# A change to a kernel

A Trainium2 kernel in raw Bass. Each change is traced through the code before it is run; then its result is given, and at the end why.

## The inputs

From the reference program:

~~~python
D_MODEL = 1024
BATCH = 1
SEQ = 256
DEPTH = 1
N_DIFF_HEADS = 4
DIFF_HEAD_DIM = 64
DIFF_V_DIM = 2 * DIFF_HEAD_DIM
DIFF_WIDTH = N_DIFF_HEADS * DIFF_V_DIM
N_MLSTM_HEADS = 4
MLSTM_QK_DIM = 64
MLSTM_V_DIM = 128
MLSTM_WIDTH = N_MLSTM_HEADS * MLSTM_V_DIM
MIX_WIDTH = DIFF_WIDTH + MLSTM_WIDTH
CONV_WIDTH = 4
CHUNK = 64
Q_BLOCK = 128
D_FF = 4 * D_MODEL
ROPE_THETA = 10000.0
EPS = 1e-6
IN_SIZES = (
    N_DIFF_HEADS * 2 * DIFF_HEAD_DIM,
    N_DIFF_HEADS * 2 * DIFF_HEAD_DIM,
    DIFF_WIDTH,
    N_MLSTM_HEADS * MLSTM_QK_DIM,
    N_MLSTM_HEADS * MLSTM_QK_DIM,
    MLSTM_WIDTH,
    MLSTM_WIDTH,
    N_MLSTM_HEADS,
    N_MLSTM_HEADS,
)
IN_WIDTH = sum(IN_SIZES)
IN_OFFSETS = tuple(int(o) for o in np.cumsum(IN_SIZES)[:-1])
CONV_CH = 2 * N_MLSTM_HEADS * MLSTM_QK_DIM
DEPTH_2 = 2
N_HEADS = 16
HEAD_DIM = D_MODEL // N_HEADS
ROPE_DIM = HEAD_DIM // 4
ROPE_THETA_2 = 500000.0
ATTN_SCALE = HEAD_DIM ** -0.5
N_DIL = len(DILATED_PAIRS)
BAND_BLOCK = 128
def setup_inputs(seed=0):
    out = dict(first_inputs(seed))
    for name, value in second_inputs(seed + 1).items():
        if name != "x":
            out[name + "_2"] = value
    return out
def setup_inputs(seed=0):
    import zlib
    import numpy as np
    out = dict(_drawn_inputs(seed))
    spreads = {}
    factors = {'conv_b': 5.146,
     'b_igate': 8.0,
     'lambda_q2': 5.863,
     'lambda_k2': 8.0,
     'a_q_norm_2': 5.524,
     'a_k_norm_2': 6.022,
     'b_q_norm_2': 7.272,
     'b_k_norm_2': 7.165,
     'ffn_conv_b_2': 8.0,
     'lambda_q1': 8.0,
     'lambda_k1': 8.0}
    for name, (base, spread) in spreads.items():
        noise = np.random.default_rng([zlib.crc32(name.encode()), seed]).standard_normal(out[name].shape)
        drawn = base * np.exp(spread * noise) if base else spread * noise
        out[name] = __import__('jax').numpy.asarray(drawn.astype(out[name].dtype))
    for name, factor in factors.items():
        out[name] = (out[name] * factor).astype(out[name].dtype)
    return out
~~~

## The kernel

This version passes the check below. Parts that the changes do not touch are left out, as marked.

~~~python
from contextlib import ExitStack, contextmanager
import numpy as np
import concourse.bass as bass
import concourse.mybir as mybir
F32 = mybir.dt.float32
F32R = mybir.dt.float32r
ALU = mybir.AluOpType
ACT = mybir.ActivationFunctionType
AX = mybir.AxisListType
P = 128
S = 256
TOK = S // P
D = 1024
KT = D // P
HD = 64
SLOTS = 4
QW = 1024
EPS = 1e-6
# ... lines 19 to 26 left out
NG = 3
# ... lines 28 to 31 left out
GROUP_AT = (1, 2, 0)
# ... lines 33 to 37 left out
def constant_tables():
# ... lines 39 to 42 left out
    src = np.arange(P)
# ... lines 44 to 63 left out
    row, col = np.arange(P)[:, None], np.arange(P)[None, :]
# ... lines 65 to 69 left out
        both = np.stack([np.cos(ang), np.sin(ang)])
        return both.reshape(2, TOK, P, dim // 2).transpose(2, 0, 1, 3)
    c["rope1"] = rope(10000.0, HD, np.arange(S))
    for name, tokens in (("rope_a", token_at), ("rope_b", np.arange(S))):
        both = rope(500000.0, ROT, tokens).transpose(0, 2, 1, 3)
# ... lines 75 to 85 left out
class Stage:
    def __init__(self, name, trips=1, uses=(), quarters=(), counts=None):
        self.name, self.trips, self.uses, self.quarters = name, trips, list(uses), list(quarters)
        self.counts = dict(counts or {})
        assert trips == 1 or len(self.quarters) % SLOTS == 0
# ... lines 91 to 115 left out
    def at(self, s, key, k, i=0):
        per = s.per.get(key, 0) if s.trips > 1 else 0
        v = s.base.get(key, 0) + k
        return v if per == 0 else i * per + v
    def filled(self, s, name, i=0):
        bank, n = s.use[name]
        return self.at(s, ("bank", bank), n + 1, i)
    def free(self, s, name, i=0):
        bank, n = s.use[name]
# ... lines 125 to 139 left out
    return Stage(name, uses=uses, counts={"hiT": 8, "mh": 4, "ms": 2, "rstd": 2, "ln_norm": 2, **more})
def fine_stage(name, banks, scale, **more):
    uses = [(f"h{k}", banks[k % 4]) for k in range(8)] + ([("scale", scale)] if scale is not None else [])
    return Stage(name, uses=uses, counts={"hiT": 8, "mh": 4, "ms": 2, "rstd": 2, "ln_norm": 2, **more})
def turn_stage(name, **more):
    return Stage(name, uses=[(f"h{j}", (2, 3, 6, 7)[j]) for j in range(4)], counts={"hiT": 8, **more})
# ... lines 146 to 164 left out
def make_plan():
    in1 = Stage(
# ... lines 167 to 171 left out
        counts={"gates": 5, "lnf": 2, "gate_w": 2, "rot": 4, "cv": 4, "conv": 4, "ecv": 1, "mqk": 2, "dve_step": 13,
# ... lines 173 to 178 left out
    mix = Stage("mix", uses=uses, quarters=[None] * 3 + ["mv1"] + [None] * 3 + ["mo1"],
                counts={"prob": 8, "pd": 8, "oms": 8, "ovar": 4, "hms": 4, "dm": 4, "wm": 4, "orstd": 4, "osq": 2, "sig": 2,
# ... lines 181 to 187 left out
    halves_a = [Stage(f"half_a{n}", uses=proj_a + attention_uses(8), quarters=q_a,
                      counts={"sq": 12, "ms8": 12, "rs8": 6, "rot": 12, "act_step": 6, "dve_step": 12,
# ... lines 190 to 192 left out
    halves_b = [Stage(f"half_b{n}", uses=proj_b + joined_uses(n),
                      quarters=[None] * 3 + ["q01"] + [None] * 3 + ["k01"] + [None] * 3 + ["v01"],
                      counts={"sq": 4, "ms8": 4, "rs8": 2, "rot": 4, "act_step": 2, "dve_step": 4,
                              **JOINED_COUNTS})
                for n in range(2)]
    acc = [(f"acc{b}", b) for b in range(4)]
    def ffn(tag):
        up = {"cv": 4, "conv": 4, "silu": 1, "u": 1, "uhi": 1, "ulo": 1, "dve_step": 4}
        folded = {**up, "half": 4, "scaled": 4}
        return [
            Stage(f"ffn_{tag}_head", uses=up_names("a") + up_names("b"),
                  quarters=up_quarters("a", BY_DEPTH) + up_quarters("b") + [None] * 2,
                  counts={k: 2 * v for k, v in up.items()}),
            Stage(f"ffn_{tag}_loop", trips=(U2 - 3) // 2, uses=up_names("a") + up_names("b"),
                  quarters=up_quarters("a") + [None] * 2 + up_quarters("b") + [None] * 2,
                  counts={k: 2 * v for k, v in folded.items()}),
            Stage(f"ffn_{tag}_tail", uses=up_names("a") + acc,
                  quarters=up_quarters("a") + [None] * 3 + ["acc3"], counts=up),
        ]
    mlp_up = {"half": 4, "u": 4, "uhi": 4, "ulo": 4}
    rows_banks, cols_banks = (4, 5, 6, 7), (4, 5, 0, 2)
    stages = [
        Stage("load", counts={"dve_step": 2}),
# ... lines 216 to 228 stand in the diff
        norm_stage("norm_b", rows_banks, rtok=1), *halves_b,
        Stage("out_b", uses=row_out_uses(), quarters=row_out_quarters()),
        norm_stage("norm_ffn_b", cols_banks, 0), *ffn("b"),
    ]
# ... lines 233 to 235 left out
def blocks_kernel(nc, ins, out, at_const, at_col, at_row):
    plan = make_plan()
    st = plan.stage
    at, filled, free = plan.at, plan.filled, plan.free
    with ExitStack() as ctx:
# ... lines 241 to 244 left out
        ps = ctx.enter_context(nc.psum_tensor("ps", [P, 8, 512], F32))
        w_in = sb("w_stage", [P, SLOTS, QW])
        w_hi = sb("w_hi", [P, SLOTS, QW], F32R)
        w_lo = sb("w_lo", [P, SLOTS, QW], F32R)
        x = sb("x", [P, TOK, D])
        xn = sb("xn", [P, TOK, D])
        o_sb = sb("o_sb", [P, TOK, D])
        aT = sb("aT", [P, KT, 2, S], F32R)
        aT_hi, aT_lo = aT[:, :, 0, :], aT[:, :, 1, :]
# ... lines 254 to 281 left out
        def col(name, j=None, n=1):
            a, w = at_col[name]
            return cols[:, a:a + w] if j is None else cols[:, a + j:a + j + n]
# ... lines 285 to 287 left out
        ident = const("ident")
# ... lines 289 to 306 left out
        def stat(name, n=1):
            if name not in cell:
                cell[name] = (sum(m for _, m in cell.values()), n)
            a, m = cell[name]
            return small[:, a:a + m]
# ... lines 312 to 327 left out
        full = [sem(f"full{b}") for b in range(8)]
        drained = [sem(f"drained{b}") for b in range(8)]
        loaded = [sem(f"loaded{q}") for q in range(SLOTS)]
        hi_done = [sem(f"hi_done{q}") for q in range(SLOTS)]
        lo_done = [sem(f"lo_done{q}") for q in range(SLOTS)]
# ... lines 333 to 339 stand in the diff
        def is_full(stg, name, i=0):
            return full[stg.use[name][0]], filled(stg, name, i)
        def is_drained(stg, name, i=0):
            return drained[stg.use[name][0]], filled(stg, name, i)
        def is_free(stg, name, i=0):
            return drained[stg.use[name][0]], free(stg, name, i)
        def bank(stg, name):
            return stg.use[name][0]
        def was_read(stg, n, i):
            by = stg.released[n]
            if isinstance(by, str):
# ... lines 351 to 357 stand in the diff
        first_late = at_const["perm_in"][0]
        first_row = at_row["lambda"][0]
        @contextmanager
        def trips(eng, stg):
# ... lines 362 to 366 left out
        class Chain:
            def __init__(self, eng, key):
                self.eng, self.key, self.n = eng, key, 0
            def enter(self, stg, i, done=0):
                self.stg, self.i, self.n = stg, i, done
            def link(self, ins):
                self.n += 1
                ins.then_inc(s[self.key], 1)
                self.eng.wait_ge(s[self.key], at(self.stg, self.key, self.n, self.i))
# ... lines 376 to 380 left out
        def _(sp):
            def load_x(h):
                sl = slice(h * 512, (h + 1) * 512)
                for t in range(TOK):
                    sp.dma_start(x[:, t, sl], ins["x"][0, t * P:(t + 1) * P, sl]).then_inc(s[f"x_in{t}{h}"], 16)
# ... lines 386 to 388 left out
            def load_cols(stg, i, n0, w, c0):
                for q in range(4):
                    sl = slice(c0, c0 + 512) if isinstance(c0, int) else bass.ds(c0, 512)
# ... lines 392 to 394 left out
                    sp.dma_start(w_in[:, slot, :].rearrange("p (k n) -> p k n", k=2),
                                 k_rows(w)[:, 2 * q:2 * q + 2, sl]).then_inc(loaded[slot], 16)
# ... lines 397 to 400 left out
            def load_up(stg, i, n0, w, c0, order=BY_PAIRS):
                for q, (pair, deep) in enumerate(order):
                    a = c0 + 2 * P * pair
                    sl = slice(a, a + 2 * P) if isinstance(a, int) else bass.ds(a, 2 * P)
# ... lines 405 to 409 left out
            def load_rows(stg, i, n0, nq, w, t0):
                for q in range(nq):
# ... lines 412 to 415 left out
                    sl = slice(r0, r0 + P) if isinstance(r0, int) else bass.ds(r0, P)
# ... lines 417 to 518 left out
        def _(pe):
# ... lines 520 to 527 left out
            def dense_rows(stg, i, n0, names, turned=None, tiles=range(KT), after=None, of=(aT_hi, aT_lo), ready=None,
                           each=None, tokens=range(TOK)):
                for k in tiles:
                    if ready:
                        pe.wait_ge(*ready[k])
                    q, kk = divmod(k, 2)
                    if stg.q0 + n0 + k == 0:
                        slot = 0
                        pe.wait_ge(s["first_lo"], 1)
# ... lines 537 to 543 stand in the diff
                    for t in tokens:
                        o = ps[:, bank(stg, names[t]), :]
                        if k == 0:
                            pe.wait_ge(*is_free(stg, names[t], i))
# ... lines 548 to 556 stand in the diff
                        each[k]()
                    if kk == 1 and after and q in after:
                        after[q]()
            def dense_cols(stg, i, n0, names, turned=None, after=None, order=BY_PAIRS, each=None, fold=False):
                for q, (pair, deep) in enumerate(order):
# ... lines 562 to 572 stand in the diff
                            if k == 0:
                                pe.wait_ge(*is_free(stg, names[f], i))
                            if fold:
                                pe.matmul(ps[:, bank(stg, names[f]), :], wh, aT[:, k, :, :].rearrange("p a s -> p (a s)"),
                                          start=(k == 0), stop=False)
                            else:
                                pe.matmul(o, wh, aT_hi[:, k, :], start=(k == 0), stop=False)
                                pe.matmul(o, wh, aT_lo[:, k, :], start=False, stop=False)
                            last = pe.matmul(o, wl, aT_hi[:, k, :], start=False, stop=(k == KT - 1))
                            if k == KT - 1:
                                last.then_inc(full[bank(stg, names[f])], 1)
                        if each and (pair, k) in each:
# ... lines 585 to 589 left out
            def last_rows(stg, n0, name, t, tiles=range(KT), of=(aT_hi, aT_lo)):
                b = bank(stg, name)
                o = ps[:, b, :]
                for k in tiles:
                    q, kk = divmod(k, 2)
                    slot = await_weights(stg, n0 + q, 0)
                    if k == 0:
                        pe.wait_ge(*is_free(stg, name))
                    wh, wl = (w[:, slot, kk * 512:(kk + 1) * 512] for w in (w_hi, w_lo))
                    ah, al = (a[:, k, t * P:(t + 1) * P] for a in of)
# ... lines 600 to 602 left out
                    if k == KT - 1:
                        last.then_inc(full[b], 1)
                    elif t == TOK - 1 and kk == 1:
                        signal(stg, n0 + q, last)
            def last_down(stg, n0, tiles, outs, release, at_u=0, ready=None):
                for f in tiles:
# ... lines 609 to 611 left out
                    for t, h in outs:
                        ah, al = (u[:, at_u + f * S + t * P:at_u + f * S + (t + 1) * P] for u in (u_hi, u_lo))
                        wh, wl = (w[:, slot, h * 512:(h + 1) * 512] for w in (w_hi, w_lo))
# ... lines 615 to 619 left out
                        if end:
                            last.then_inc(full[2 * t + h], 1)
                        elif release and (t, h) == outs[-1]:
                            signal(stg, n0 + f, last)
            def down(stg, i, n0, tiles, first=False, ready=None):
                for f in tiles:
# ... lines 626 to 628 left out
                    for t in range(TOK):
                        ah, al = (u[:, f * S + t * P:f * S + (t + 1) * P] for u in (u_hi, u_lo))
                        for h in range(2):
                            wh, wl = (w[:, slot, h * 512:(h + 1) * 512] for w in (w_hi, w_lo))
# ... lines 633 to 637 left out
            def turn(stg, src, order, t, ks):
                for k in ks:
                    b = bank(stg, f"h{k // 2}")
                    if t == 0 and k % 2 == 0:
                        pe.wait_ge(*is_free(stg, f"h{k // 2}"))
                    o = ps[:, b, (k % 2) * S:(k % 2 + 1) * S]
                    if order is None:
                        m, o = ident, o[:, t * P:(t + 1) * P]
                    else:
                        m = const("perm_in")
                        o = o.rearrange("p (r t c) -> p r t c", t=TOK, c=8)[:, :, t, :]
                    last = pe.transpose(o, src[:, t, k * P:(k + 1) * P], m)
                    if t == TOK - 1 and k % 2 == 1:
                        last.then_inc(full[b], 1)
# ... lines 652 to 658 stand in the diff
                    o = ps[:, b, (k // 4) * S:(k // 4 + 1) * S]
                    if order is None:
                        m, o = ident, o[:, t * P:(t + 1) * P]
                    else:
                        m = const("perm_in")
                        o = o.rearrange("p (r t c) -> p r t c", t=TOK, c=8)[:, :, t, :]
                    last = pe.transpose(o, x[:, t, k * P:(k + 1) * P], m)
                    if t:
                        last.then_inc(full[b], 1)
            def turn_x(name, ready, t, ks, order=None):
                pe.wait_ge(*ready[t][ks[0] // (KT // 2)])
                turn(st[name], x, order, t, ks)
            def spread_scale(name):
                stg = st[name]
                pe.wait_ge(s["rstd"], at(stg, "rstd", 2))
                pe.wait_ge(*is_free(stg, "scale"))
# ... lines 675 to 678 left out
                last.then_inc(full[b], 1)
            def pick_scale(name):
                stg = st[name]
                pe.wait_ge(s["rstd"], at(stg, "rstd", 2))
                pe.wait_ge(*is_free(stg, "scale"))
# ... lines 684 to 689 left out
                last.then_inc(full[b], 1)
            def scores(stg, un, u):
                banks = [bank(stg, f"s{h}{u}") for h in "AB"]
                for h in "AB":
                    pe.wait_ge(*is_free(stg, f"s{h}{u}"))
# ... lines 695 to 729 left out
            def own_values(un, v, b):
                turned, qt = turned_ring[v % 2], un["queries"][0]
# ... lines 732 to 739 left out
            def unit_values(un, v, b):
                turned = turned_ring[v % 2]
# ... lines 742 to 784 left out
            def spin(n, o, m):
                for _ in range(n):
                    pe.matmul(o, m, m, start=True, stop=True)
# ... lines 788 to 819 left out
            for u in range(MIX_STEPS):
# ... lines 821 to 870 left out
                if 0 <= h < NH1:
# ... lines 872 to 881 left out
                    last.then_inc(full[2], 1)
                    r0 = (h % 2) * HD
                    pe.wait_ge(*is_free(S_, f"ls{h}"))
# ... lines 885 to 891 left out
                    last.then_inc(full[b], 1)
                g = u - HEAD_STEP - 3
                if 0 <= g < NH1:
                    if g == 0:
                        pe.wait_ge(s["const_ready"], 1)
                    pe.wait_ge(*is_free(S_, f"lo{g}"))
                    pe.wait_ge(*is_drained(S_, f"ls{g}"))
# ... lines 899 to 901 left out
                    pe.matmul(ps[:, LO_BANKS[g], 256:385], w[:, 2 * P:3 * P], vm(1)[:, g, 0:129],
                              start=False, stop=True).then_inc(full[LO_BANKS[g]], 1)
# ... lines 904 to 914 left out
            pe.wait_ge(*is_drained(MIX, "lo1"))
# ... lines 916 to 918 left out
            pe.wait_ge(*is_drained(MIX, "lo3"))
            for t in range(TOK):
                turn(st["turn_mix"], o_sb, None, t, range(6, 8))
            dense_rows(S_, 0, 0, ("r0", "r2"), "turn_mix", tiles=HIGH)
            last_rows(S_, 4, "r1", 0)
            last_rows(S_, 4, "r3", 1, range(5))
# ... lines 925 to 933 stand in the diff
            def hidden_tiles(stg, n, i):
                return lambda f: await_hidden(stg, n + f, i)
            A4, B4 = [f"a{f}" for f in range(4)], [f"b{f}" for f in range(4)]
            S_ = st["mlp_head"]
            dense_cols(S_, 0, 0, A4, "norm_mlp", each={(0, 1): lambda: turn_fine("norm_mlp", mlp_ready, 1, HIGH)},
# ... lines 939 to 946 left out
            ready = after_post("post_mlp")
            pe.wait_ge(s["const_late"], 16)
            last_down(S_, 0, range(4), ((0, 0), (0, 1)), False, ready=hidden_tiles(S_, -3, 0))
            last_down(S_, 0, range(4), ((1, 0),), False)
            turn_fine("norm_a", ready, 0, LOW, "in")
# ... lines 952 to 960 stand in the diff
                    n = g * 12
                    if g > 0:
                        dense_rows(S_, 0, n, (f"q{g}0", f"q{g}1"))
                    elif turned:
                        dense_rows(S_, 0, n, (f"q{g}0", f"q{g}1"), turned, after=after, each=each)
# ... lines 966 to 970 left out
                    if g < groups - 1:
                        dense_rows(S_, 0, n + 8, v, tiles=range(KT - 1))
                        turn_heads(S_, (f"kt{g}0", f"kt{g}1"), 0, 4 * g + 4)
                        dense_rows(S_, 0, n + 8, v, tiles=[KT - 1])
                    else:
# ... lines 976 to 978 left out
                        for nm in (f"kt{g}0", f"kt{g}1"):
                            pe.wait_ge(*is_drained(S_, nm))
# ... lines 981 to 989 left out
            def project_out(tag):
                stg, name = st[f"out_{tag}"], f"norm_ffn_{tag}"
                ready = after_sum(f"out_{tag}", "r")
                of = (oT_hi, oT_lo)
# ... lines 994 to 1057 left out
        def _(act):
            chain = Chain(act, "act_step")
            norm_chain, post_chain = Chain(act, "ln_norm"), Chain(act, "ln_post")
            LN_EXP = "natural_log_exp_and_others"
            def split(stg, n, i=0):
                if stg.q0 + n + SLOTS >= plan.nq:
                    return
                slot = plan.slot(stg, n)
                act.wait_ge(*was_read(stg, n, i))
                act.wait_ge(loaded[slot], (plan.turn(stg, n, i, SLOTS) + 1) * 16)
                act.activation(w_hi[:, slot, :], w_in[:, slot, :], ACT.Copy).then_inc(hi_done[slot], 1)
# ... lines 1069 to 1076 stand in the diff
                    if k % 2 == 0:
                        act.wait_ge(*is_full(stg, f"h{k // 2}"))
                    g = 1.0 if gain is None else gain[:, k:k + 1]
                    o = ps[:, bank(stg, f"h{k // 2}"), (k % 2) * S:(k % 2 + 1) * S]
                    act.activation(aT_hi[:, k, :], o, ACT.Copy, scale=g).then_inc(s["hiT"], 1)
            LOW, HIGH = range(KT // 2), range(KT // 2, KT)
            def turned_fine(stg, gain, ks):
                for k in ks:
                    act.wait_ge(*is_full(stg, f"h{k}"))
# ... lines 1086 to 1092 stand in the diff
                    .then_inc(s["mh"], 1)
            def norm_rstd(stg, t):
                norm_chain.enter(stg, 0, t)
                act.wait_ge(s["ms"], at(stg, "ms", t + 1))
                rsqrt(stat("rstd", 2)[:, t:t + 1], stat("ms", 2)[:, t:t + 1], stat("lnms", 2)[:, t:t + 1], "rstd",
                      norm_chain)
            def keep_scale(stg):
                act.wait_ge(*is_full(stg, "scale"))
                b = bank(stg, "scale")
                act.activation(rbc[:], ps[:, b, 0:S], ACT.Copy).then_inc(drained[b], 1)
            def post_square(out_stage, rows_, t, h, scale=None):
                n = 2 * t + h
                act.wait_ge(*is_full(out_stage, f"{rows_}{n}"))
                act.activation(hid[:].rearrange("p a b -> p (a b)")[:, h * 512:(h + 1) * 512],
                               ps[:, n, :], ACT.Square, scale=D ** -0.5 if scale is None else scale[:, t:t + 1],
                               accum_out=stat("msq", 4)[:, n:n + 1]).then_inc(s["msq"], 1)
# ... lines 1109 to 1116 stand in the diff
            def exps(stg, un, u):
                for h in range(2):
                    act.wait_ge(*is_drained(stg, f"s{'AB'[h]}{u}"))
                    for i, (c, W, _) in enumerate(un["rows"]):
                        sc = score_ring[u % 3][:, h, c:c + W]
                        last = act.activation(sc, sc, ACT.Exp, scale=-1.0,
                                              bias=stat(f"nmax{u % 2}", 4)[:, 2 * i + h:2 * i + h + 1],
                                              accum_out=stat(f"den{u % 2}", 4)[:, 2 * i + h:2 * i + h + 1])
                    last.then_inc(s["prob"], 1)
            def attention(stg, units, last):
                n, per = len(units), units[0]["per"]
                for u in range(1, n + 4):
                    if u <= n:
                        v = u - 1
                        b = bank(stg, f"pA{v}")
                        act.wait_ge(*is_full(stg, f"pA{v}"))
                        act.activation(turned_ring[v % 2][:, 0, 0:3 * P], ps[:, b, 0:3 * P], ACT.Copy)\
                            .then_inc(drained[b], 1)
# ... lines 1135 to 1139 left out
                    if i == 0 and 0 <= j < n // per:
                        act.wait_ge(*is_full(stg, f"o{j}"))
# ... lines 1142 to 1144 left out
                    if i == 0 and 0 <= j < n // per:
                        act.wait_ge(*is_drained(stg, f"o{j}"))
                        act.activation(heads_to(oT_hi, units[per * j]), heads_from(headed[j % 2], units[per * j]),
                                       ACT.Copy).then_inc(s["ohi"], 1)
            def evac_v(stg, name, i, dst, scale, src=None):
                act.wait_ge(*is_full(stg, name, i))
                b = bank(stg, name)
                src = ps[:, b, :] if src is None else src
                act.activation(dst, src, ACT.Copy, scale=scale).then_inc(drained[b], 1)
            def evac_q(stg, name, i, j0, scale):
                act.wait_ge(*is_full(stg, name, i))
# ... lines 1156 to 1158 left out
                last.then_inc(drained[b], 1)
            def evac_k(stg, name, i, j0, scale):
                act.wait_ge(*is_full(stg, name, i))
# ... lines 1162 to 1201 left out
            for pair in range(2):
                splits(S_, range(8 + 2 * pair, 10 + 2 * pair))
                for f in (2 * pair, 2 * pair + 1):
                    act.wait_ge(*is_drained(S_, f"mqk{f}"))
                    act.activation(hid[:, f, :], scaled[:, f, :], ACT.Identity, scale=col("cw1", f * 4 + 3),
                                   bias=col("cb1", f)).then_inc(s["cv"], 1)
# ... lines 1208 to 1245 left out
            for u in range(MIX_STEPS):
# ... lines 1247 to 1267 left out
                if u < n:
# ... lines 1269 to 1272 left out
                    for g in range(2):
                        c = g * W
                        last = act.activation(prob[:, u % 3, c:c + W], sm[:, u % 2, c:c + W], ACT.Exp, scale=-1.0,
                                              bias=stat(f"nmax{u % 2}", 4)[:, g:g + 1],
# ... lines 1277 to 1285 left out
                if 0 <= h < NH1:
                    act.wait_ge(*is_drained(S_, f"m{h}"))
                    if h >= 2:
                        act.wait_ge(*is_drained(S_, f"ls{h - 2}"))
                    for c, W, t in ((0, S, 0), (S, P, 1)):
                        last = act.activation(wmat[:, h % 2, c:c + W], lsm(h)[:, c:c + W], ACT.Exp, scale=-1.0,
                                              bias=atok[:, 0, t, h:h + 1])
# ... lines 1293 to 1319 left out
            chain.leave()
            S_ = st["out1"]
            splits(S_, range(4))
            ready, post, nrm = after_post("post_mix"), st["post_mix"], st["norm_mlp"]
            post_square(S_, "r", 0, 0)
            post_square(S_, "r", 0, 1)
            post_rstd(post, 0)
            post_square(S_, "r", 1, 0)
            splits(S_, [4, 5])
            norm_square(ready, 0, 0)
# ... lines 1330 to 1337 stand in the diff
            norm_square(ready, 1, 1)
            norm_rstd(nrm, 0)
            norm_rstd(nrm, 1)
            def second_half(stg, i, names, f):
                act.wait_ge(*is_full(stg, names[f], i))
                act.activation(second[:, f, :], ps[:, 4 + f, S:2 * S], ACT.Copy).then_inc(s["half"], 1)
            def halves_up(stg, i, n0, names):
                for pair in range(2):
                    split(stg, n0 + 2 * pair, i)
                    for f in (2 * pair, 2 * pair + 1):
# ... lines 1348 to 1373 left out
            def project_heads(S_, i, groups, layer, units):
                n = [0]
                nrm = st[f"norm_{'ab'[layer]}"]
                of = [layer * 3 + g for g in GROUP_AT] if groups == NG else [layer * 3]
                def head_squares(names):
                    if n[0] == 0:
                        act.wait_ge(s["rtok"], at(nrm, "rtok", 1))
                    for t in range(TOK):
                        act.wait_ge(*is_full(S_, names[t], i))
# ... lines 1383 to 1492 left out
            ready, post, nrm = after_post("post_mlp"), st["post_mlp"], st["norm_a"]
            mean_scale = stat("r2_mean", 2)
            act.wait_ge(s["r2"], at(st["norm_mlp"], "r2", 1))
            post_square(S_, "acc", 0, 0, mean_scale)
            post_square(S_, "acc", 0, 1, mean_scale)
# ... lines 1498 to 1514 stand in the diff
                ready, gain = after_sum(stg.name, "r"), col(f"g_f{tag}")
                splits(stg, range(4))
                norm_square(ready, 0, 0)
                norm_square(ready, 1, 0)
                norm_square(ready, 0, 1)
                splits(stg, [4])
                turned(nrm, gain, LOW)
                splits(stg, [5, 6, 7])
                norm_square(ready, 1, 1)
                norm_rstd(nrm, 0)
                norm_rstd(nrm, 1)
# ... lines 1526 to 1606 left out
        def _(dve):
            chain = Chain(dve, "dve_step")
            link = chain.link
# ... lines 1610 to 1616 left out
            def splits(stg, ns, i=0):
                for n in ns:
                    split(stg, n, i)
            def turned(stg, gain, ks=range(KT)):
                for k in ks:
                    if k % 2 == 0:
                        dve.wait_ge(s["hiT"], at(stg, "hiT", k + 2))
# ... lines 1624 to 1628 left out
                    if k % 2 == 1:
                        ins_.then_inc(drained[b], 1)
            LOW, HIGH = range(KT // 2), range(KT // 2, KT)
            def turned_fine(stg, gain, ks):
                for k in ks:
                    dve.wait_ge(s["hiT"], at(stg, "hiT", k + 1))
                    b = bank(stg, f"h{k}")
                    dve.scalar_tensor_tensor(out=aT_lo[:, k, :], in0=ps[:, b, (k // 4) * S:(k // 4 + 1) * S],
                                             scalar=gain[:, k:k + 1], in1=aT_hi[:, k, :].bitcast(F32), op0=ALU.mult,
                                             op1=ALU.subtract).then_inc(drained[b], 1)
            def norm_mean(stg, t, squares):
                dve.wait_ge(s["mh"], at(stg, "mh", squares))
                m = stat("mh", 4)
                dve.tensor_tensor(stat("ms", 2)[:, t:t + 1], m[:, 2 * t:2 * t + 1], m[:, 2 * t + 1:2 * t + 2],
                                  ALU.add).then_inc(s["ms"], 1)
            def token_scale(stg, src):
                dve.tensor_copy(stat("rtok", 2), src)
                dve.tensor_scalar(stat("rtok8", 2), src, HD ** -0.5, None, ALU.mult).then_inc(s["rtok"], 1)
                dve.wait_ge(s["rtok"], at(stg, "rtok", 1))
# ... lines 1648 to 1671 stand in the diff
                dve.wait_ge(*is_full(out_stage, f"{rows_}{b}"))
                dve.tensor_tensor(x[:, t, sl], ps[:, b, :], x[:, t, sl], ALU.add).then_inc(drained[b], 1)
            def first_split(slot):
                dve.wait_ge(hi_done[slot], 1)
                dve.tensor_tensor(w_lo[:, slot, :], w_in[:, slot, :], w_hi[:, slot, :].bitcast(F32),
                                  ALU.subtract).then_inc(lo_done[slot], 1)
            def maxima(stg, un, u):
                if u >= 3:
                    dve.wait_ge(*is_full(stg, f"pB{u - 3}"))
                for h in range(2):
                    b = bank(stg, f"s{'AB'[h]}{u}")
                    dve.wait_ge(*is_full(stg, f"s{'AB'[h]}{u}"))
                    for i, (c, W, mask) in enumerate(un["rows"]):
                        dve.sem_inc(s["unit"], 1)
# ... lines 1686 to 1688 left out
                    last.then_inc(drained[b], 1)
            def attention(stg, units, last):
                n, per = len(units), units[0]["per"]
                for u in range(1, n + 3):
                    if u <= n:
# ... lines 1694 to 1701 left out
                        dve.wait_ge(*is_full(stg, f"pB{v}"))
                        dve.tensor_copy(turned_ring[v % 2][:, 1, 0:3 * P], ps[:, b, 0:3 * P]).then_inc(drained[b], 1)
# ... lines 1704 to 1706 left out
                    if i == 0 and 0 <= j < n // per:
# ... lines 1708 to 1711 left out
                        dve.tensor_tensor(headed[j % 2], ps[:, b, 0:S], sums_over[j % 2], ALU.mult)\
                            .then_inc(drained[b], 1)
# ... lines 1714 to 1751 left out
                dve.tensor_scalar(rope_r[:, :, t, :], rp[:, :, t, :], stat("rstd", 2)[:, t:t + 1], None, ALU.mult)
# ... lines 1753 to 1879 left out
            for u in range(MIX_STEPS):
# ... lines 1881 to 1910 left out
                if 0 <= h < NH1:
# ... lines 1912 to 1914 left out
                    dve.scalar_tensor_tensor(out=lsm(h)[:, 0:S + P], in0=ps[:, b, 0:S + P], scalar=HD ** -0.5,
                                             in1=wmat[:, h % 2, 0:S + P], op0=ALU.mult, op1=ALU.mult)                        .then_inc(drained[b], 1)
# ... lines 1917 to 1952 left out
            chain.leave()
            S_, post, nrm, gain = st["out1"], st["post_mix"], st["norm_mlp"], row("mix_post")
            dve.wait_ge(s["rows_late"], 16)
            splits(S_, range(4))
            post_keep(S_, "r", gain, 0, 0)
            post_mean(post, 0)
            post_keep(S_, "r", gain, 0, 1)
            post_add(post, S_, "r", 0)
            post_keep(S_, "r", gain, 1, 0)
# ... lines 1962 to 1969 stand in the diff
            norm_mean(nrm, 0, 2)
            norm_mean(nrm, 1, 4)
            def add_halves(stg, i, names, n, f):
                dve.wait_ge(s["half"], at(stg, "half", 4 * (n - 1) + f + 1, i))
                dve.tensor_tensor(summed[:, f, :], ps[:, 4 + f, 0:S], second[:, f, :], ALU.add)\
                    .then_inc(drained[4 + f], 1)
            def relu_square(stg, i, names, f):
                dve.wait_ge(*is_drained(stg, names[f], i))
# ... lines 1978 to 1996 left out
            dve.wait_ge(s["rstd"], at(st["norm_mlp"], "rstd", 2))
            dve.tensor_tensor(r2, stat("rstd", 2), stat("rstd", 2), ALU.mult)
# ... lines 1999 to 2017 left out
            def project_heads(S_, i, groups, layer, units):
                n = [0]
                of = [layer * 3 + g for g in GROUP_AT] if groups == NG else [layer * 3]
# ... lines 2021 to 2069 left out
                dve.tensor_scalar(vv[:, 1, 0:512], ps[:, b, :], stat("rtok", 2)[:, 1:2], None,
                                  ALU.mult).then_inc(drained[b], 1)
            def ffn(tag):
# ... lines 2073 to 2157 left out
                chain.leave()
            S_, post, nrm, gain = st["mlp_tail"], st["post_mlp"], st["norm_a"], row("mlp_post")
            dve.wait_ge(s["const_late"], 16)
            dve.wait_ge(s["r2"], at(st["norm_mlp"], "r2", 1))
            post_keep(S_, "acc", gain, 0, 0, r2)
            post_mean(post, 0)
# ... lines 2164 to 2174 stand in the diff
            turned_fine(nrm, col("g_a"), range(2, 4))
# ... lines 2176 to 2181 stand in the diff
            dve.sem_inc(drained[bank(nrm, "scale")], 1)
            def out_to_norm(tag):
                stg, nrm = st[f"out_{tag}"], st[f"norm_ffn_{tag}"]
                gain = col(f"g_f{tag}")
                splits(stg, range(4))
# ... lines 2187 to 2190 left out
                turned(nrm, gain, LOW)
# ... lines 2192 to 2216 left out
            dve.wait_ge(s["rstd"], at(nrm, "rstd", 2))
# ... lines 2218 to 2287 left out
~~~

## The check

Each version is built for the chip and then run in the instruction-level simulator with its race detector on. The run must end, and the outputs must be finite and agree with the reference within bounds. A version can fail by a data race, a semaphore race, a deadlock, NaN or inf, wrong values, a read of memory that it has not written, or a refusal by the build. The simulator fills memory that was never written with NaN and refuses most reads of bytes that still belong to an earlier tile.

## Change 1, to the kernel above

~~~diff
--- before.py
+++ after.py
@@ -216,13 +216,13 @@
         norm_stage("norm_in1", rows_banks, 6, rtok=1), in1, mix,
         turn_stage("turn_mix"),
         Stage("out1", uses=row_out_uses(), quarters=row_out_quarters()),
-        Stage("post_mix", counts={"msq": 4, "pms": 2, "prstd": 2, "ln_post": 2, "x_new": 4}),
+        Stage("post_mix", counts={"msq": 4, "pms": 2, "kept": 1, "prstd": 2, "ln_post": 2, "x_new": 5}),
         fine_stage("norm_mlp", (0, 1, 2, 6), None, r2=1),
         Stage("mlp_head", uses=up_names("a") + up_names("b"),
               quarters=up_quarters("a") + up_quarters("b") + [None] * 4, counts={k: 2 * v for k, v in mlp_up.items()}),
         Stage("mlp_loop", trips=U1 - 2, uses=up_names("a"), quarters=up_quarters("a") + [None] * 4, counts=mlp_up),
         Stage("mlp_tail", uses=acc, quarters=[None] * 3 + ["acc3"]),
-        Stage("post_mlp", counts={"msq": 4, "pms": 2, "prstd": 2, "ln_post": 2, "x_new": 4}),
+        Stage("post_mlp", counts={"msq": 4, "pms": 2, "kept": 1, "prstd": 2, "ln_post": 2, "x_new": 5}),
         fine_stage("norm_a", rows_banks, 6, rtok=1), *halves_a,
         Stage("out_a", uses=row_out_uses(), quarters=row_out_quarters()),
         norm_stage("norm_ffn_a", cols_banks, 0), *ffn("a"),
@@ -333,7 +333,7 @@
         used = [sem(f"used{q}") for q in range(SLOTS)]
         s = {n: sem(n) for n in (
             "x_in00", "x_in01", "x_in10", "x_in11", "ident_in", "gain_in", "cols_in", "const_in", "const_late", "rows_in",
-            "rows_late", "gate_in", "first_in", "first_hi", "first_lo", "stored", "ln_norm", "ln_post", "hiT", "mh", "ms", "rstd", "rtok", "conv", "act_step", "dve_step",
+            "rows_late", "gate_in", "first_in", "first_hi", "first_lo", "stored", "ln_norm", "ln_post", "kept", "hiT", "mh", "ms", "rstd", "rtok", "conv", "act_step", "dve_step",
             "gates", "lnf", "rot", "cv", "ecv", "mqk", "prob", "pd", "oms", "wm",
             "orstd", "osq", "hms", "dm", "ovar", "sig", "sq", "ms8", "rs8", "silu", "u", "uhi", "ulo", "msq", "pms", "prstd", "x_new",
             "half", "scaled", "r2", "lam", "zeroed", "const_ready", "gate_w", "unit", "rd", "rdb", "bc", "ohi", "olo")}
@@ -351,7 +351,7 @@
                 return is_full(stg, by, i)
             return used[by[0][1]], at(stg, by[0], by[1], i)
         def after_post(name):
-            return [[(s["x_new"], at(st[name], "x_new", 2 * t + h + 1)) for h in range(2)] for t in range(TOK)]
+            return [[(s["x_new"], at(st[name], "x_new", n)) for n in after] for after in ((1, 1, 2, 2), (3, 4, 5, 5))]
         def after_sum(name, rows_):
             return [[is_drained(st[name], f"{rows_}{2 * t + h}") for h in range(2)] for t in range(TOK)]
         in_ready = [[(s[f"x_in{t}{h}"], 16) for h in range(2)] for t in range(TOK)]
@@ -537,7 +537,7 @@
                     else:
                         slot = await_weights(stg, n0 + q, i)
                     if each:
-                        pe.wait_ge(*is_drained(st[turned], f"h{k}"))
+                        pe.wait_ge(s["hiT"], at(st[turned], "hiT", k + 1))
                     elif turned and kk == 0:
                         pe.wait_ge(*is_drained(st[turned], f"h{q}"))
                     wh, wl = (w[:, slot, kk * 512:(kk + 1) * 512] for w in (w_hi, w_lo))
@@ -548,9 +548,18 @@
                         ah, al = (a[:, k, t * P:(t + 1) * P] for a in of)
                         pe.matmul(o, ah, wh, start=(k == 0), stop=False)
                         pe.matmul(o, ah, wl, start=False, stop=False)
-                        last = pe.matmul(o, al, wh, start=False, stop=(k == KT - 1))
-                        if k == KT - 1:
-                            last.then_inc(full[bank(stg, names[t])], 1)
+                        if not each:
+                            last = pe.matmul(o, al, wh, start=False, stop=(k == KT - 1))
+                            if k == KT - 1:
+                                last.then_inc(full[bank(stg, names[t])], 1)
+                    if each:
+                        pe.wait_ge(*is_drained(st[turned], f"h{k}"))
+                        for t in tokens:
+                            b = bank(stg, names[t])
+                            last = pe.matmul(ps[:, b, :], of[1][:, k, t * P:(t + 1) * P], wh, start=False,
+                                             stop=(k == KT - 1))
+                            if k == KT - 1:
+                                last.then_inc(full[b], 1)
                     if kk == 1 and q < 3 and TOK - 1 in tokens:
                         signal(stg, n0 + q, last)
                     if each and k in each:
@@ -562,11 +571,24 @@
                     slot = await_weights(stg, n0 + q, i)
                     for kk in range(4):
                         k = 4 * deep + kk
-                        if each:
+                        first = each and (pair, k) == (0, 0)
+                        if first:
+                            pe.wait_ge(s["hiT"], at(st[turned], "hiT", 1))
+                            for f in range(2):
+                                wh, wl = (w[:, slot, f * P:(f + 1) * P] for w in (w_hi, w_lo))
+                                o = ps[:, bank(stg, names[f]), 0:S]
+                                pe.wait_ge(*is_free(stg, names[f], i))
+                                pe.matmul(o, wh, aT_hi[:, 0, :], start=True, stop=False)
+                                pe.matmul(o, wl, aT_hi[:, 0, :], start=False, stop=False)
+                            pe.wait_ge(*is_drained(st[turned], "h0"))
+                            for f in range(2):
+                                last = pe.matmul(ps[:, bank(stg, names[f]), S:2 * S], w_hi[:, slot, f * P:(f + 1) * P],
+                                                 aT_lo[:, 0, :], start=True, stop=False)
+                        elif each:
                             pe.wait_ge(*is_drained(st[turned], f"h{k}"))
                         elif turned and kk % 2 == 0:
                             pe.wait_ge(*is_drained(st[turned], f"h{k // 2}"))
-                        for f in (2 * pair, 2 * pair + 1):
+                        for f in () if first else (2 * pair, 2 * pair + 1):
                             c0 = kk * 2 * P + (f % 2) * P
                             wh, wl = (w[:, slot, c0:c0 + P] for w in (w_hi, w_lo))
                             o = ps[:, bank(stg, names[f]), 0:S]
@@ -652,7 +674,7 @@
             LOW, HIGH = range(KT // 2), range(KT // 2, KT)
             def turn_fine(name, ready, t, ks, order=None):
                 stg = st[name]
-                pe.wait_ge(*ready[t][ks[0] // 4])
+                pe.wait_ge(*ready[t][ks[0] // 2])
                 for k in ks:
                     b = bank(stg, f"h{k}")
                     pe.wait_ge(*is_free(stg, f"h{k}" if t else f"h{k % 4}"))
@@ -925,9 +947,9 @@
             turn_fine("norm_mlp", ready, 0, LOW)
             turn_fine("norm_mlp", ready, 0, HIGH)
             last_rows(S_, 4, "r3", 1, range(5, KT))
-            spin(9, ps[:, 7, 0:P], ident)
-            turn_fine("norm_mlp", ready, 1, LOW)
-            spin(2, ps[:, 7, 0:P], ident)
+            spin(7, ps[:, 7, 0:P], ident)
+            for pair in range(2):
+                turn_fine("norm_mlp", ready, 1, range(2 * pair, 2 * pair + 2))
             mlp_ready = ready
             def await_hidden(stg, n, i):
                 pe.wait_ge(s["ulo"], at(stg, "ulo", n, i))
@@ -952,9 +974,9 @@
             turn_fine("norm_a", ready, 0, HIGH, "in")
             last_down(S_, 0, range(4), ((1, 1),), True)
             pe.wait_ge(*is_drained(S_, "acc2"))
-            spin(10, ps[:, 2, 0:P], ident)
-            turn_fine("norm_a", ready, 1, LOW, "in")
-            spin(4, ps[:, 2, 0:P], ident)
+            spin(8, ps[:, 2, 0:P], ident)
+            for pair in range(2):
+                turn_fine("norm_a", ready, 1, range(2 * pair, 2 * pair + 2), "in")
             a_ready = ready
             def project_heads(S_, groups, units, turned=None, after=None, each=None):
                 for g in range(groups):
@@ -1069,8 +1091,8 @@
             def splits(stg, ns, i=0):
                 for n in ns:
                     split(stg, n, i)
-            def rsqrt(dst, src, tmp, key, chain=chain):
-                chain.link(act.activation(tmp, src, ACT.Ln, bias=EPS))
+            def rsqrt(dst, src, tmp, key, chain=chain, more=EPS):
+                chain.link(act.activation(tmp, src, ACT.Ln, bias=more))
                 act.activation(dst, tmp, ACT.Exp, scale=-0.5).then_inc(s[key], 1)
             def turned(stg, gain, ks=range(KT)):
                 for k in ks:
@@ -1086,7 +1108,7 @@
                     o = ps[:, bank(stg, f"h{k}"), (k // 4) * S:(k // 4 + 1) * S]
                     act.activation(aT_hi[:, k, :], o, ACT.Copy, scale=gain[:, k:k + 1]).then_inc(s["hiT"], 1)
             def norm_square(x_ready, t, h):
-                act.wait_ge(*x_ready[t][h])
+                act.wait_ge(*x_ready[t][2 * h + 1 if len(x_ready[t]) == 4 else h])
                 scratch = sqb[:, h, :] if t else u32[:, h * 512:(h + 1) * 512]
                 act.activation(scratch, x[:, t, h * 512:(h + 1) * 512], ACT.Square,
                                scale=D ** -0.5, accum_out=stat("mh", 4)[:, 2 * t + h:2 * t + h + 1])\
@@ -1109,8 +1131,9 @@
             def post_rstd(stg, t):
                 post_chain.enter(stg, 0, t)
                 act.wait_ge(s["pms"], at(stg, "pms", t + 1))
-                rsqrt(stat("prstd", 2)[:, t:t + 1], stat("pms", 2)[:, t:t + 1], stat("lnp", 2)[:, t:t + 1], "prstd",
-                      post_chain)
+                act.wait_ge(s["msq"], at(stg, "msq", 2 * t + 2))
+                rsqrt(stat("prstd", 2)[:, t:t + 1], stat("msq", 4)[:, 2 * t + 1:2 * t + 2], stat("lnp", 2)[:, t:t + 1],
+                      "prstd", post_chain, stat("pms", 2)[:, t:t + 1])
             def first_split(slot):
                 act.wait_ge(loaded[slot], 16)
                 act.activation(w_hi[:, slot, :], w_in[:, slot, :], ACT.Copy).then_inc(hi_done[slot], 1)
@@ -1330,8 +1353,8 @@
             norm_square(ready, 0, 1)
             post_square(S_, "r", 1, 1)
             post_rstd(post, 1)
+            turned_fine(nrm, col("g_mlp"), LOW)
             splits(S_, [6])
-            turned_fine(nrm, col("g_mlp"), LOW)
             turned_fine(nrm, col("g_mlp"), HIGH)
             splits(S_, [7])
             norm_square(ready, 1, 0)
@@ -1498,17 +1521,16 @@
             post_rstd(post, 0)
             post_square(S_, "acc", 1, 0, mean_scale)
             norm_square(ready, 0, 0)
-            norm_square(ready, 0, 1)
-            norm_rstd(nrm, 0)
-            splits(S_, [0])
+            splits(S_, [0, 1])
             post_square(S_, "acc", 1, 1, mean_scale)
             post_rstd(post, 1)
-            splits(S_, [1])
             turned_fine(nrm, col("g_a"), LOW)
             splits(S_, [2, 3])
+            norm_square(ready, 0, 1)
             norm_square(ready, 1, 0)
             norm_square(ready, 1, 1)
             turned_fine(nrm, col("g_a"), HIGH)
+            norm_rstd(nrm, 0)
             norm_rstd(nrm, 1)
             def out_to_norm(tag):
                 stg, nrm = st[f"out_{tag}"], st[f"norm_ffn_{tag}"]
@@ -1648,24 +1670,33 @@
             def post_keep(out_stage, rows_, gain, t, h, scale=None):
                 b = 2 * t + h
                 sl = slice(h * 512, (h + 1) * 512)
-                dve.wait_ge(s["msq"], at(st["post_mix" if out_stage is st["out1"] else "post_mlp"], "msq", b + 1))
+                done = s["kept"] if b == 3 else drained[b]
+                if b == 3:
+                    dve.wait_ge(*is_full(out_stage, f"{rows_}3"))
+                else:
+                    dve.wait_ge(s["msq"], at(st["post_mix" if out_stage is st["out1"] else "post_mlp"], "msq", b + 1))
                 if scale is None:
-                    dve.tensor_tensor(xn[:, t, sl], ps[:, b, :], gain[:, sl], ALU.mult).then_inc(drained[b], 1)
+                    dve.tensor_tensor(xn[:, t, sl], ps[:, b, :], gain[:, sl], ALU.mult).then_inc(done, 1)
                 else:
                     dve.scalar_tensor_tensor(out=xn[:, t, sl], in0=ps[:, b, :], scalar=scale[:, t:t + 1],
-                                             in1=gain[:, sl], op0=ALU.mult, op1=ALU.mult).then_inc(drained[b], 1)
+                                             in1=gain[:, sl], op0=ALU.mult, op1=ALU.mult).then_inc(done, 1)
             def post_mean(stg, t):
                 m = stat("msq", 4)
-                dve.wait_ge(s["msq"], at(stg, "msq", 2 * t + 2))
-                dve.tensor_tensor(stat("pms", 2)[:, t:t + 1], m[:, 2 * t:2 * t + 1], m[:, 2 * t + 1:2 * t + 2],
-                                  ALU.add).then_inc(s["pms"], 1)
+                dve.wait_ge(s["msq"], at(stg, "msq", 2 * t + 1))
+                dve.tensor_scalar(stat("pms", 2)[:, t:t + 1], m[:, 2 * t:2 * t + 1], EPS, None, ALU.add)                    .then_inc(s["pms"], 1)
             def post_add(stg, out_stage, rows_, t, hs=range(2)):
                 dve.wait_ge(s["prstd"], at(stg, "prstd", t + 1))
                 for h in hs:
-                    sl = slice(h * 512, (h + 1) * 512)
-                    dve.wait_ge(*is_drained(out_stage, f"{rows_}{2 * t + h}"))
-                    dve.scalar_tensor_tensor(out=x[:, t, sl], in0=xn[:, t, sl], scalar=stat("prstd", 2)[:, t:t + 1],
-                                             in1=x[:, t, sl], op0=ALU.mult, op1=ALU.add).then_inc(s["x_new"], 1)
+                    if (t, h) == (1, 1):
+                        dve.wait_ge(s["kept"], at(stg, "kept", 1))
+                        dve.sem_inc(drained[3], 1)
+                    else:
+                        dve.wait_ge(*is_drained(out_stage, f"{rows_}{2 * t + h}"))
+                    W = 256 if (t, h) == (1, 0) else 512
+                    for c in range(h * 512, (h + 1) * 512, W):
+                        sl = slice(c, c + W)
+                        dve.scalar_tensor_tensor(out=x[:, t, sl], in0=xn[:, t, sl], scalar=stat("prstd", 2)[:, t:t + 1],
+                                                 in1=x[:, t, sl], op0=ALU.mult, op1=ALU.add).then_inc(s["x_new"], 1)
             def sum_half(out_stage, rows_, t, h):
                 b = 2 * t + h
                 sl = slice(h * 512, (h + 1) * 512)
@@ -1962,8 +1993,10 @@
             splits(S_, [4, 5])
             post_mean(post, 1)
             post_keep(S_, "r", gain, 1, 1)
-            post_add(post, S_, "r", 1)
-            turned_fine(nrm, col("g_mlp"), LOW)
+            post_add(post, S_, "r", 1, [0])
+            turned_fine(nrm, col("g_mlp"), range(2))
+            post_add(post, S_, "r", 1, [1])
+            turned_fine(nrm, col("g_mlp"), range(2, 4))
             splits(S_, [6])
             turned_fine(nrm, col("g_mlp"), HIGH)
             splits(S_, [7])
@@ -2164,11 +2197,10 @@
             post_keep(S_, "acc", gain, 0, 1, r2)
             post_add(post, S_, "acc", 0)
             post_keep(S_, "acc", gain, 1, 0, r2)
-            norm_mean(nrm, 0, 2)
             post_mean(post, 1)
+            splits(S_, [0])
             post_keep(S_, "acc", gain, 1, 1, r2)
             post_add(post, S_, "acc", 1, [0])
-            splits(S_, [0])
             turned_fine(nrm, col("g_a"), range(2))
             splits(S_, [1])
             post_add(post, S_, "acc", 1, [1])
@@ -2176,6 +2208,7 @@
             splits(S_, [2])
             turned_fine(nrm, col("g_a"), HIGH)
             splits(S_, [3])
+            norm_mean(nrm, 0, 2)
             norm_mean(nrm, 1, 4)
             dve.wait_ge(*is_full(nrm, "scale"))
             token_scale(nrm, ps[:, bank(nrm, "scale"), 0:2])
~~~

### Trace

1. The hunks in order.
 - Plan: `post_mix` and `post_mlp` gain `kept` 1, and `x_new` goes from 4 to 5.
 - Semaphores: `kept` is added.
 - `after_post`: four thresholds per token tile.
 - `dense_rows` with `each`: waits on `hiT` for the hi products, then on `drained` for the lo products.
 - `dense_cols`: a `first` branch for (pair, k) = (0, 0), touching `names[0]` and `names[1]` in columns 0:S and S:2S.
 - `turn_fine`: index `ks[0] // 2`; `turn_fine` t=1 runs in pairs and `spin` is shorter.
 - `rsqrt`: bias argument `more`; `norm_square`: new index.
 - `post_rstd`, `post_mean`: `pms` becomes first half plus EPS, used as the Ln bias.
 - ACT order around `turned_fine` and `splits`, in both norms.
 - `post_keep`: bank 3 no longer waits for `msq`. `post_add`: 256-wide pieces for (1,0), and `sem_inc(drained[3])`.
 - DVE order in both norms.

2. Do the `x_new` counts agree? `post_add` t=0 emits 1 and 2. (1,0) with W = 256 emits 3 (columns 512 wide cut at 0 and 256) and 4; (1,1) emits 5. The total of 5 matches the plan. In `turn_fine`, LOW at t=0 uses index 0, threshold 1, columns 0 to 511; HIGH uses index 2, threshold 2. At t=1 pair 0 waits for 3 and reads columns 0 to 255, pair 1 waits for 4 and reads 256 to 511, and HIGH waits for 5. `norm_square` takes index 1 or 3: 1, 2 for t=0 and 4, 5 for t=1. Every threshold covers its columns.

3. Is the new mean complete? `post_mean` waits for `msq` 2t+1 and writes m[2t] + EPS into `pms`. `post_rstd` waits for `pms` t+1 and `msq` 2t+2, then takes Ln(m[2t+1] + pms), the former sum with EPS. The bias is a [128,1] operand, which ScalarE accepts, and `act.wait_ge(s["msq"], ...)` orders the accumulator output before it is read. The value is unchanged.

4. Is bank 3 released too early? `post_keep` for b = 3 signals `kept`; `drained[3]` rises only in `post_add` (1,1), after `prstd` 2 and `kept` 1. `prstd` 2 follows `msq` 4, so ACT's square of bank 3 has finished, and `kept` covers the DVE read. `drained[3]` still gets one increment.

5. May ACT and DVE read bank 3 together? `post_square` (1,1) waits for `is_full`, and `post_keep` now waits for `is_full(out_stage, f"{rows_}3")` alone. Nothing orders these two reads. The Trainium skill, PSUM page, says a ScalarE read with a VectorE read on one bank and quadrant raises `PSUM_COLLISION`. Both only read, so no byte is in dispute; whether this detector reports a pair of reads does not show in the code. The exposure stays open as possible.

6. Do the reordered queues block? For `norm_a`, DVE runs post_add 0, post_keep (1,0), post_mean 1, split 0, post_keep (1,1). Split 0 needs the slot released by `last_down(S_, 0, range(4), ((1, 1),), True)`, which on PE follows only the t=0 `turn_fine` calls, met by `x_new` 1 and 2. ACT's `splits(S_, [0, 1])` needs the same event before `post_square` (1,1). `norm_mean` 0 now precedes `norm_mean` 1 at the end, ACT emits all four `mh` in order, and only then waits for `ms`. For `norm_mlp`, DVE does `turned_fine` 0 to 1 after `x_new` 4, and PE issues both pairs after 3 and 4. No cycle appears.

7. `dense_rows` with `each`: for k the hi matmuls wait `hiT` k+1, so `aT_hi[:, k]` is written; then `drained` h{k} covers `aT_lo`. `start` is set only by the first hi matmul at k = 0 per bank, and `stop` and `full` come on the lo matmul at k = 7. `last` is defined before `signal`. This is clean.

8. `dense_cols`, the `first` branch, traced for f = 0. First `pe.matmul(o, wh, aT_hi[:, 0, :], start=True, stop=False)` with o = columns 0:256 of the bank; then `wl` added. After `drained` h0: `pe.matmul(ps[:, bank(stg, names[f]), S:2 * S], ..., aT_lo[:, 0, :], start=True, stop=False)`, in columns 256:512 of the same 2 KiB bank and the same 128 partitions.

9. Does the second `start=True` disturb columns 0:256, whose group is still open? The Trainium skill, PSUM page, states that `first_mm` clears the written bits over the whole 2 KiB bank on the quadrants written, not just the addressed columns. So after step 8 the bits of columns 256:512 are set again by the write itself, and those of 0:256 are clear, with the k = 0 partial sum still there as data.

10. Follow k = 1. Under `fold`, `pe.matmul(ps[:, bank(stg, names[f]), :], wh, aT[:, k, :, :]...` has `start=(k == 0)` = False over 512 columns. Columns 256:512 accumulate properly. Columns 0:256 have clear bits, so they are overwritten: w_hi·hi + w_lo·hi of k = 0 is lost. k = 2 to 7 then accumulate on the reduced sum. The former code issued one 512-wide start per bank, so its bits stayed set.

11. Is `fold` in force there? The tail of the `mlp_head` call is left out, but `add_halves` sums `ps[:, 4 + f, 0:S]` with `second`, a copy of S:2S, so the mlp path does use both halves. Were `fold` off, later lo products would go to 0:S and the overwrite at k = 1 would be the same. Either way the loss follows.

12. Size of the loss: hidden tiles 0 and 1 (256 of the mlp's hidden units) lack 128 of 1024 contraction rows, for all 256 tokens. Their pre-activations are off by roughly a third of their spread, then squared and carried through the down projection and both later layers. Nothing later restores them. All values remain finite.

13. Weighing: the bank 3 read pair is a possible collision; the second `start=True` in an open bank is certain on every schedule and has no order to save it. Counts, releases and queue orders close. The forecast is finite but wrong outputs, from the lost k = 0 term.

Verdict before the run: it gives wrong values (chance of passing: 12 in 100).

### Result

The version failed with a data race.

~~~text
PsumBankConflict: PSUM bank conflict (core 0): Activation READ(ps) and the earlier DVE READ(ps) both use PSUM bank 3, partitions 0-31, and nothing orders them: the earlier instruction is DVE instruction #238 and engine Activation is only synchronized with DVE instructions through #234.
Prior Instruction I-8981 : DVE TensorTensor wait:S[full3]>=6 out=[dt.float32@xn_set+1536:[[2048, 128], [1, 512]]] in=[dt.float32@ps_set+1536:[[4096, 128], [1, 512]], dt.float32@rows_set+512:[[2432, 128], [1, 512]]] op=AluOpType.mult  update:S[kept]++1
Current Instruction I-6516 : ACT Activation wait:S[full3]>=6 out=[dt.float32@hid_set+512:[[1024, 128], [1, 512]], dt.float32@small_set+99:[[256, 128], [1, 1]]] in=[dt.float32@ps_set+1536:[[4096, 128], [1, 512]], 0, 0.03125, 0] func=ActivationFunctionType.Square  update:S[msq]++1
~~~

## Trying a fix

Step 5 found it: I-8981 (DVE #238, `kept`) and I-6516 (ACT Square, `msq`) both wait only `full3` >= 6; ACT is synchronized through DVE #234. Restoring `post_keep`'s `msq` wait orders them and keeps the square first. Steps 9 and 10's second `start=True` also needs clearing.

~~~diff
--- before.py
+++ after.py
@@ -584,5 +584,5 @@
                             for f in range(2):
                                 last = pe.matmul(ps[:, bank(stg, names[f]), S:2 * S], w_hi[:, slot, f * P:(f + 1) * P],
-                                                 aT_lo[:, 0, :], start=True, stop=False)
+                                                 aT_lo[:, 0, :], start=False, stop=False)
                         elif each:
                             pe.wait_ge(*is_drained(st[turned], f"h{k}"))
@@ -1672,8 +1672,5 @@
                 sl = slice(h * 512, (h + 1) * 512)
                 done = s["kept"] if b == 3 else drained[b]
-                if b == 3:
-                    dve.wait_ge(*is_full(out_stage, f"{rows_}3"))
-                else:
-                    dve.wait_ge(s["msq"], at(st["post_mix" if out_stage is st["out1"] else "post_mlp"], "msq", b + 1))
+                dve.wait_ge(s["msq"], at(st["post_mix" if out_stage is st["out1"] else "post_mlp"], "msq", b + 1))
                 if scale is None:
                     dve.tensor_tensor(xn[:, t, sl], ps[:, b, :], gain[:, sl], ALU.mult).then_inc(done, 1)
~~~

`msq` 4 now precedes the DVE read of bank 3 in both norms, and `post_mean` 1 is issued before it, so ACT can still reach `prstd` 2. With `start=False` the lo product overwrites columns whose bits the first hi product cleared, and the open group in 0:S survives. No count changes. The remaining risk is another fault hidden behind the first, or a simulator rule on a group opened without a start. Chance of passing: 82 in 100.

The patched version passed the check.

The pass confirms that the restored `msq` wait orders the bank 3 reads; the patched version was not run on a chip. This cures the fault and gives up the overlap of the DVE multiply with ACT's square. `kept` and the `sem_inc` of `drained[3]` stay, though the multiply could now raise `drained[3]` itself. The `start=False` hunk was not tested alone, so the run does not prove that it was needed.

## Why change 1 failed

The deciding rule is on the Trainium skill's PSUM page: two engines on one bank and quadrant conflict, reads against reads included. The passing kernel was protected because `post_keep` waited for the count that ACT's square of the same bank raises on completion. A chip could be harmed too where the two reads overlap in time: the page measured ScalarE-read against VectorE-read as `PSUM_COLLISION`, status 1004, with colliding readers mostly getting wrong data.

The trace in hindsight. Step 5 found the pair but left it open, on the ground that "Both only read, so no byte is in dispute" and "whether this detector reports a pair of reads does not show in the code". The page it cited measured that colliding readers mostly get wrong data, so sharing no written byte does not make the pair harmless; the result classes the bank conflict as a data race. Step 13 then called the pair "a possible collision" and ranked it below wrong values. The missing order shows in the code, and `post_keep` in `out1` comes before the `mlp_head` columns, so the bank conflict is met first. Step 4 is right but covers only the release of the bank. Step 3's "The value is unchanged" holds only up to rounding, since EPS is now added to the first half before the halves are summed; this has no part in the failure.

Steps 8 to 12 describe a second fault, the extra `start=True` into columns S:2S of an open bank. By the PSUM page it would lose the k = 0 hi products of 0:S. The patched version has `start=False` there, so it does not have it; its effect in the failing version was not seen, since the run stopped at the bank conflict.

To carry over. When a change replaces a wait on another engine's reader by a wait on the bank being full, check whether that reader waits for the same fill: two engines reading one PSUM bank and quadrant need an order even though neither writes.
